# A change to a kernel

A Trainium2 kernel in raw Bass. Each change is traced through the code before it is run; then its result is given, and at the end why.

## The inputs

From the reference program:

~~~python
D_MODEL = 1024
BATCH = 1
SEQ = 512
DEPTH = 1
CTX_LEN = 256
GRID_W = 64
D_MIX = D_MODEL
RW_WIDTH = D_MIX // 2
RW_HEAD = 64
RW_HEADS = RW_WIDTH // RW_HEAD
DECAY_LORA = 64
AAA_LORA = 64
MLA_WIDTH = D_MIX - RW_WIDTH
MLA_HEADS = 8
QK_NOPE = 64
QK_ROPE = 32
QK_DIM = QK_NOPE + QK_ROPE
V_HEAD = MLA_WIDTH // MLA_HEADS
Q_LORA = 384
KV_LORA = 256
AXIS_DIM = QK_ROPE // 2
ROPE_THETA = 10000.0
Q_BLOCK = 128
NORM_EPS = 1e-6
LNX_EPS = 64e-5
ATTN_SCALE = QK_DIM ** -0.5
N_SHIFT = 3 * RW_WIDTH + 2 * DECAY_LORA + 2 * AAA_LORA
MLA_LAT = Q_LORA + KV_LORA + QK_ROPE
D_IN = N_SHIFT + RW_WIDTH + MLA_LAT + MLA_WIDTH
SPLITS = (N_SHIFT, N_SHIFT + RW_WIDTH, N_SHIFT + RW_WIDTH + MLA_LAT)
DEPTH_2 = 4
N_MIXERS = 3
HEAD_DIM = 64
MIX_WIDTH = D_MODEL
A_HEADS = 16
A_KV_HEADS = 4
A_GROUP = A_HEADS // A_KV_HEADS
A_IN = A_HEADS * HEAD_DIM + 2 * A_KV_HEADS * HEAD_DIM + MIX_WIDTH
B_HEADS = MIX_WIDTH // HEAD_DIM
WIN_H = 8
WIN_W = 16
C_HEADS = MIX_WIDTH // (2 * HEAD_DIM)
def setup_inputs(seed=0):
    out = dict(first_inputs(seed))
    for name, value in second_inputs(seed + 1).items():
        if name != "x":
            out[name + "_2"] = value
    return out
def setup_inputs(seed=0):
    import zlib
    import numpy as np
    out = dict(_drawn_inputs(seed))
    spreads = {}
    factors = {'ada_b': 3.98,
     'norm_g': 3.642,
     'rw_w2': 8.0,
     'rw_a0': 8.0,
     'rw_kk': 7.687,
     'rw_ka': 8.0,
     'rw_lnx_g': 8.0,
     'rw_lnx_b': 8.0,
     'mla_q_norm_g': 8.0,
     'mla_kv_norm_g': 8.0,
     'mla_w_uq': 4.961,
     'norm_g_2': 8.0,
     'ada_b_2': 7.901,
     'a_q_g_2': 8.0,
     'a_k_g_2': 8.0,
     'b_q_g_2': 8.0,
     'b_k_g_2': 8.0,
     'b_rpb_2': 8.0,
     'c_q_g_2': 8.0,
     'c_k_g_2': 8.0,
     'c_lam_q1_2': 64.0,
     'c_lam_k1_2': 64.0,
     'c_lam_q2_2': 7.788,
     'c_lam_k2_2': 22.007,
     'c_subln_g_2': 8.0}
    for name, (base, spread) in spreads.items():
        noise = np.random.default_rng([zlib.crc32(name.encode()), seed]).standard_normal(out[name].shape)
        drawn = base * np.exp(spread * noise) if base else spread * noise
        out[name] = jnp.asarray(drawn.astype(out[name].dtype))
    for name, factor in factors.items():
        out[name] = (out[name] * factor).astype(out[name].dtype)
    return out
~~~

## The kernel

This version passes the check below. Parts that the changes do not touch are left out, as marked.

~~~python
import math
from dataclasses import dataclass
from contextlib import ExitStack, contextmanager
import numpy as np
import concourse.bass as bass
from concourse import mybir
F32 = mybir.dt.float32
ALU = mybir.AluOpType
ACT = mybir.ActivationFunctionType
AX = mybir.AxisListType.X
P = 128
D = 1024
KT = D // P
SEQ, CTX = 512, 256
XT, CT = SEQ // P, CTX // P
NT = XT + CT
TOK = SEQ + CTX
GRID = 64
EPS = 1e-6
WCOLS = 512
# ... lines 21 to 23 left out
CH = 64
# ... lines 25 to 28 left out
Q_LORA, KV_LORA, QK_ROPE, QK_NOPE = 384, 256, 32, 64
# ... lines 30 to 62 left out
def shape_rope(axis):
# ... lines 64 to 66 left out
    row, col = (tok // GRID).astype(np.float32), (tok % GRID).astype(np.float32)
# ... lines 68 to 74 left out
    both = np.stack([c, s]).reshape(2, NT, P, 4 * n)
    return np.ascontiguousarray(both.transpose(2, 0, 1, 3))
def shape_window():
    col, key = np.arange(P) % QCOLS, np.arange(KCOLS)[None]
# ... lines 79 to 84 left out
def wide(ap, axis, n):
    a = ap.unsqueeze(axis)
    shape = list(a.shape)
    shape[axis] = n
    return a.broadcast_to(shape)
QCOLS, KCOLS, SPAN = 16, 32, 48
# ... lines 91 to 93 left out
class Counter:
    def __init__(self, sem):
        self.sem, self.base, self.count = sem, 0, 0
    def tick(self, n=1):
        self.count += n
        return self.sem, n
    def now(self):
        return self.sem, self.count
    def at(self, n):
        return self.sem, self.base + n
class Weights:
# ... lines 105 to 109 left out
        self.through = []
# ... lines 111 to 116 left out
    def send(self, sync, used=None):
        until = min((self.next if used is None else used) + self.SLOTS, len(self.chunks))
        while self.sent < until:
            n = self.sent
            src, rows, width = self.chunks[n]
            if n >= self.SLOTS:
                for semaphore, count in self.through[n - self.SLOTS]:
                    sync.wait_ge(semaphore, count)
# ... lines 125 to 127 left out
    def send_next(self, sync):
        src, rows, width = self.chunks[self.sent]
        for semaphore, count in self.through[self.sent - self.SLOTS]:
            sync.wait_ge(semaphore, count)
        dst = self.slots[self.sent % self.SLOTS][:, 0:rows * width].rearrange("p (k n) -> p k n", k=rows)
        sync.dma_start(dst, src).then_inc(self.loaded[self.sent % self.SLOTS].sem, 16)
        self.sent += 1
    def get(self, eng, again=None):
# ... lines 136 to 138 left out
        _, rows, width = self.chunks[n]
# ... lines 140 to 148 left out
        self.psum = self.stack.enter_context(nc.psum_tensor("psum", [P, 8 * 512], F32))
# ... lines 150 to 156 left out
    def bank(self, i, n=1):
        return self.psum[:, 512 * i:512 * (i + n)]
# ... lines 159 to 233 left out
    last = {}
# ... lines 235 to 243 left out
        last[v] = done
# ... lines 245 to 251 left out
def mod_operands(pr, dve, silu_w, pick, block, step, chunks=1):
# ... lines 253 to 259 left out
    at = 2 * (chunks - 1 - c)
# ... lines 261 to 266 left out
def mod_columns(pe, ps, rows, pick):
    n = pick.shape[1]
    for f in range(4):
        last = pe.matmul(ps[:, n * f:n * f + n], rows[:, P * f:P * f + P], pick[:, :], start=True, stop=True)
    return last
# ... lines 272 to 276 left out
def begin_stage(pr, out_t, bias_col, g_col):
# ... lines 278 to 282 left out
    with pr.stage() as (block, local):
        silu_w, pick = local("silu_wide", [P, KT, 32]), local("pick_rows", [P, 2])
# ... lines 285 to 293 left out
        def _(pe):
# ... lines 295 to 311 left out
            def columns(c):
                pe.wait_ge(*copied.at(c + 1))
                mod_columns(pe, sums(c), rows[:, c % 2, :], pick).then_inc(*turned.tick())
# ... lines 315 to 335 left out
        def _(act):
# ... lines 337 to 345 left out
            def move(i):
                act.wait_ge(*flipped.at(i + 1))
                act.activation(out_t[:, 4:KT, P * i:P * i + P],
                               pr.bank(2 * (i % 2) + 1).rearrange("p (f t) -> p f t", f=4), ACT.Copy).then_inc(*moved_a.tick())
            def copy_rows(c):
# ... lines 351 to 353 left out
                act.activation(rows[:, c % 2, :], pr.bank(4 + c % 2), ACT.Copy).then_inc(*copied.tick())
# ... lines 355 to 433 left out
def layer_in_stage(pr, layer, kind, ctx_out, q_t, k_t, v_s, z_s, follow=None):
# ... lines 435 to 442 left out
    units = []
# ... lines 444 to 468 left out
    with pr.stage() as (block, local):
# ... lines 470 to 473 left out
        at = 2 * WCOLS + (2 * NT * 64 if rope else 2 * 64)
# ... lines 475 to 492 left out
        def a_block(p, row, col):
            return pr.h_t[:, KH * col:KH * col + KH, P * (2 * p + row):P * (2 * p + row) + P]
# ... lines 495 to 605 left out
        def _(act):
            zs = 0
            def move(j):
# ... lines 609 to 620 left out
                act.activation(dst, src, ACT.Copy).then_inc(*moved.tick())
            def take_first(x):
# ... lines 623 to 625 left out
                act.activation(p1, part_of(2 * (plain + x), 0), ACT.Copy).then_inc(*p1_out.tick())
            def read_unit(i):
                nonlocal zs
                c, ck, part, t = units[i]
                wait_projected(act, i + 1)
                if ck in ("q", "k", "kv"):
# ... lines 632 to 636 left out
                    if ck == "kv":
                        act.activation(v_s[:, t, 0:256], ps(i)[:, 256:512], ACT.Copy)\
                            .then_inc(*v_copied.tick())
                elif ck == "v":
                    act.activation(v_dst(t, part), ps(i), ACT.Copy).then_inc(*v_copied.tick())
                else:
                    if zs >= 2:
                        act.wait_ge(*z_gated.at(zs - 1))
                    act.activation(z_s[:, t, WCOLS * part:WCOLS * part + WCOLS], ps(i)[:, :], ACT.Copy, scale=0.5)
                    act.activation(tanh_z[:, zs % 2, :], ps(i)[:, :], ACT.Tanh, scale=0.5).then_inc(*z_read.tick())
                    zs += 1
# ... lines 648 to 674 left out
        def _(pool):
# ... lines 676 to 712 left out
            def right_sums(c, piece):
                w = pr.weights.get(pool, w_next + c)
                ks = slice(2 * (piece // 4), 2 * (piece // 4) + 2)
                hs = slice(KH + 2 * (piece // 4), KH + 2 * (piece // 4) + 2)
# ... lines 717 to 761 left out
        def _(dve):
            steps = 0
            zs = 0
# ... lines 765 to 840 left out
            def gate_of(i):
                nonlocal zs
                c, ck, part, t = units[i]
                dve.wait_ge(*z_read.at(zs + 1))
                zv = z_s[:, t, WCOLS * part:WCOLS * part + WCOLS]
                dve.scalar_tensor_tensor(zv, tanh_z[:, zs % 2, :], 1.0, zv, ALU.add, ALU.mult)\
                    .then_inc(*z_gated.tick())
                zs += 1
# ... lines 849 to 932 left out
def pair_units(pairs):
    units, groups = [], []
    for pair in pairs:
        tiles, group = pair["tiles"], len(groups)
        if pair["joined"]:
            for x in range(2):
                units.append(dict(group=group, at=2 * P * x, joined=True, rows=64, tiles=tiles[2 * x:2 * x + 2]))
        else:
            for x, tile in enumerate(tiles):
                units.append(dict(group=group, at=P * x, joined=False, **tile))
        groups.append(dict(dst=pair["dst"], last=len(units) - 1, z=[t["z"] for t in tiles]))
    return units, groups
def pair_attention(pr, local, pairs, next_mod, spare=None, entry=None):
    (scored, maxed, exped, filled, taken_a, taken_v, summed, scaled, mixed, finished, operands) = (
        pr.counter(s) for s in (
            "at_scored", "at_maxed", "at_exped", "at_turned", "at_moved_a", "at_moved_v", "at_chained", "at_weighted",
            "at_mixed", "at_stored", "mod_operands"))
# ... lines 950 to 952 left out
    units, groups = pair_units(pairs)
    n, n_pairs = len(units), len(units) // 2
    by_rows = units[0]["rows"] == 64
    SIDE, OUT = pr.bank(6), pr.bank(7)
    rows_at = {(2 * c + 2 if n_pairs > 12 else c): c for c in range(6 if next_mod else 0)}
    columns_at = max(rows_at, default=-2) + 1
    gates_at = {g["last"] // 2: x for x, g in enumerate(groups)}
# ... lines 960 to 966 left out
    gate_t = local("gate_t", [P, SEQ])
# ... lines 968 to 970 left out
    if next_mod:
        mod_rows = local("mod_rows", [P, WCOLS])
        silu_w, pick = local("silu_wide", [P, KT, 42]), local("pick_rows", [P, 12])
# ... lines 974 to 983 left out
    def blocks_of(i):
        if joined(i):
            return [(m, CTX * t + P * kt) for m in range(2) for kt in range(2) for t in range(2)]
        kts = range(units[i]["keys"] // P)
        if i % 2:
            return [(m, P * kt) for m in (1, 0) for kt in kts]
        return [(m, P * kt) for kt in kts for m in range(2)]
# ... lines 991 to 1001 left out
    def tensor(pe, part):
# ... lines 1003 to 1005 left out
        def score(i, m, a, b):
            unit = units[i]
            if joined(i):
                tile = unit["tiles"][a // CTX]
                return pe.matmul(score_at(i, m)[:, a:b], tile["q"][m], tile["k"][m], start=True, stop=True)
            return pe.matmul(score_at(i, m)[:, a:b], unit["q"][m], unit["k"][m][:, a:b], start=True, stop=True)
        def score_pair(p):
            c, d = 2 * p, 2 * p + 1
            if joined(c):
                for i in (c, d):
                    if p:
                        wait_taken(p - 1, i - c if joined(2 * p - 1) else 2 * (i - c))
                    for a in range(0, SEQ, CTX):
                        for m in (1, 0):
                            last = score(i, m, a, a + CTX)
# ... lines 1021 to 1061 left out
        def side_free(p):
            before = [c for at, c in rows_at.items() if at < p]
            if before:
                pe.wait_ge(*rows_taken.at(max(before) + 1))
            if 0 <= columns_at < p:
                pe.wait_ge(*columns_out.at(1))
        def turn_pair(p):
            a, b = 2 * p, 2 * p + 1
            blocks = [prob[:, i % 2, m, at:at + P] for i in (a, b) for m, at in blocks_of(i)]
            zs = groups[gates_at[p]]["z"] if p in gates_at else []
            def wait_gates():
                pe.wait_ge(*scaled.at(b))
                if gates_at[p]:
                    pe.wait_ge(*finished.at(gates_at[p]))
                side_free(p)
            pe.wait_ge(*exped.at(2 * a + 2))
            low = [turn_bank(0, x // 8)[:, 64 * (x % 8):64 * (x % 8) + 64] for x in range(len(blocks))]
            high = [turn_bank(1, x // 8)[:, 64 * (x % 8):64 * (x % 8) + 64] for x in range(len(blocks))]
            low += [SIDE[:, 64 * x:64 * x + 64] for x in range(len(zs))]
            high += [OUT[:, 256 + 64 * x:256 + 64 * x + 64] for x in range(len(zs))]
            for x, block in enumerate(blocks + zs):
# ... lines 1083 to 1090 left out
                pe.transpose(low[x], block[0:64, :], pr.eye[0:64, 0:64])
                last = pe.transpose(high[x], block[64:128, :], pr.eye[64:128, 64:128])
                if x < len(blocks) and x % 8 == 7:
                    last.then_inc(*filled.tick())
            if zs:
                last.then_inc(*gates_turned.tick())
        def do_mix(i):
            unit = units[i]
            wait_taken(i // 2, steps(i // 2) - 1 if i % 2 else steps(i // 2) - 2)
            if unit["at"] == 0 and unit["group"]:
                pe.wait_ge(*finished.at(unit["group"]))
            if i % 2 == 0 and i // 2 in gates_at:
                pe.wait_ge(*gate_out.at(gates_at[i // 2] + 1))
            if joined(i):
                for kt in range(2):
                    for m in range(2):
                        x = turned_at(i, m, P * kt)
                        last = pe.matmul(OUT[64 * m:64 * m + 64, unit["at"]:unit["at"] + CTX], unit["tiles"][0]["v"][m][kt],
                                         prob_t[:, x:x + 2, :].rearrange("p x q -> p (x q)"), start=(kt == 0), stop=(kt == 1))
# ... lines 1110 to 1112 left out
            for kt in range(kts):
                for m in range(2):
                    last = pe.matmul(OUT[64 * m:64 * m + 64, unit["at"]:unit["at"] + P], unit["v"][m][kt],
                                     prob_t[:, turned_at(i, m, P * kt), :], start=(kt == 0), stop=(kt == kts - 1))
            last.then_inc(*mixed.tick())
        def wait_gates_out(p):
            done = [x for at, x in gates_at.items() if at <= p]
# ... lines 1120 to 1140 left out
        for p in range(n_pairs):
# ... lines 1142 to 1150 left out
            if p == columns_at:
                side_free(p)
                wait_gates_out(p)
                mod_columns(pe, SIDE[:, 0:48], mod_rows, pick).then_inc(*columns_done.tick())
    def scalar(act, part):
        def do_exp(i, m):
            act.wait_ge(*maxed.at(2 * i + 2 - m))
            if i >= 2:
                act.wait_ge(*filled.at(steps_before(i // 2 - 1) + steps(i // 2 - 1) - (0 if i % 2 else 1)))
            if joined(i):
                for t in range(2):
                    cols, x = slice(CTX * t, CTX * t + CTX), 2 * m + t
# ... lines 1163 to 1169 left out
        def take_step(p, e):
            act.wait_ge(*filled.at(steps_before(p) + e + 1))
# ... lines 1172 to 1174 left out
            act.activation(dst, src, ACT.Copy).then_inc(*taken_a.tick())
        def take_gate(group):
            if group:
                act.wait_ge(*finished.at(group))
            act.wait_ge(*gates_turned.at(group + 1))
            by_halves = gate_t[:, :].rearrange("p (x h q) -> p h x q", h=2, q=64)
            act.activation(by_halves[:, 0, :, :], SIDE[:, 0:256].rearrange("p (x q) -> p x q", q=64), ACT.Copy)
            act.activation(by_halves[:, 1, :, :], OUT[:, 256:512].rearrange("p (x q) -> p x q", q=64), ACT.Copy)\
# ... lines 1183 to 1190 left out
        for p in range(n_pairs):
            if 0 <= columns_at == p - 1:
                act.wait_ge(*columns_done.at(1))
                act.activation(pr.mod_sums[:, :, :].rearrange("p (c f) v -> p c f v", c=6),
                               SIDE[:, 0:48].rearrange("p (f c v) -> p c f v", c=6, v=2), ACT.Copy)\
# ... lines 1196 to 1204 left out
    def vector(dve, part, beside_second=None):
# ... lines 1206 to 1216 left out
        def do_inverse(i):
# ... lines 1218 to 1220 left out
            sums = slice(0, 4 if joined(i) else 2)
            dve.reciprocal(inv[:, i % 4, sums], total[:, i % 4, sums]).then_inc(*summed.tick())
        def take_step(p, e):
            dve.wait_ge(*filled.at(steps_before(p) + e + 1))
# ... lines 1225 to 1228 left out
        def finish(group):
            dve.wait_ge(*mixed.at(groups[group]["last"] + 1))
            dve.wait_ge(*gate_out.at(group + 1))
            dst = groups[group]["dst"]
            out, gate = OUT, gate_t[:, :]
            if units[groups[group]["last"]]["joined"]:
                out, gate = (x.rearrange("p (j q) -> p j q", j=2) for x in (out, gate))
            dve.tensor_tensor(dst, out, gate, ALU.mult).then_inc(*finished.tick())
# ... lines 1237 to 1242 left out
        for p in range(n_pairs):
# ... lines 1244 to 1256 left out
            if p == 0:
                if beside_second:
                    beside_second()
                if next_mod:
                    mod_operands(pr, dve, silu_w, pick, 1, operands, 6)
                do_inverse(0)
                do_inverse(1)
            if p in rows_at:
                c = rows_at[p]
                dve.wait_ge(*rows_done.at(c + 1))
                mod_take(dve, mod_rows[:, :], SIDE, c, rows_taken.at(max(c, 1))).then_inc(*rows_taken.tick())
        finish(len(groups) - 1)
# ... lines 1269 to 1312 left out
def window_pairs(q_t, k_t, v_s, v_mixed, z_s):
    pairs = []
    for j in range(8):
        rows = [slice(64 * m, 64 * m + 64) for m in range(2)]
        head = [slice(64 * (2 * j + m), 64 * (2 * j + m + 1)) for m in range(2)]
        tiles = [dict(window=None, keys=CTX, q=[q_t[s, j, P * t:P * t + P] for s in rows],
# ... lines 1319 to 1321 left out
        pairs.append(dict(pair=j, tiles=tiles, dst=q_t[:, j, SEQ:TOK], shape=lambda x: x))
    for j in range(8):
        rows = [slice(64 * m, 64 * m + 64) for m in range(2)]
        head = [slice(64 * (2 * j + m), 64 * (2 * j + m + 1)) for m in range(2)]
        tiles = []
        for t in range(XT):
# ... lines 1328 to 1338 left out
            tiles.append(dict(window=WINDOW_KIND[t], keys=2 * CTX, q=qs, k=ks, v=vs, z=z_s[:, t, P * j:P * j + P]))
        dst = q_t[:, j, 0:SEQ].rearrange("p (r t c) -> p t r c", t=XT, c=QCOLS)
        pairs.append(dict(pair=j, tiles=tiles, dst=dst,
                          shape=lambda x: x.rearrange("p (t r c) -> p t r c", t=XT, c=QCOLS)))
    return pairs
def window_attention(pr, local, entry, q_t, k_t, v_s, z_s):
    (scored, biased, maxed, exped, filled, emptied, summed, scaled, mixed, finished, operands) = (
        pr.counter(s) for s in (
            "at_scored", "at_weighted", "at_maxed", "at_exped", "at_turned", "at_moved_a", "at_chained",
            "at_combined", "at_mixed", "at_stored", "mod_operands"))
# ... lines 1349 to 1351 left out
    scratch = pr.h_t[:, :, :].rearrange("p k t -> p (k t)")
    v_mixed = scratch[:, 0:3 * D].rearrange("p (t n) -> p t n", t=3)
    prob_t = scratch[:, 3 * D:5 * D].rearrange("p (u h x q) -> p u h x q", u=2, h=2, x=8)
    pairs = window_pairs(q_t, k_t, v_s, v_mixed, z_s)
    units, groups = [], []
    for pair in pairs:
        for col, tile in enumerate(pair["tiles"]):
            units.append(dict(group=len(groups), pair=pair["pair"], col=col, last=col == len(pair["tiles"]) - 1, **tile))
# ... lines 1360 to 1366 stand in the diff
        return units[i]["keys"] // P
    fills = {}
    for i in range(n + 1):
        if i < n:
            fills["probs", i] = len(fills) + 1
        if i and units[i - 1]["last"]:
            fills["gate", units[i - 1]["group"]] = len(fills) + 1
        if i == mod_cols_at:
            fills["mod_cols"] = len(fills) + 1
    def biased_by(i):
# ... lines 1377 to 1385 stand in the diff
    raw = entry.late[1][:, 0:16 * SPAN].rearrange("p (m r c) -> p m r c", m=2, r=8)
    window = local("window", [P, 3 * KCOLS + 2])
    neg_max = local("neg_max", [P, 4, 2])
    total = local("total", [P, 4, 2])
    inv = local("inv_total", [P, 4, 2])
    mod_rows = entry.late[0][:, WCOLS:2 * WCOLS]
    silu_w, pick = local("silu_wide", [P, KT, 42]), local("pick_rows", [P, 12])
    def table(x):
# ... lines 1394 to 1396 left out
    def beside(i, m):
        return pr.bank(2 * (i % 3) + m)[:, CTX:2 * CTX]
    def turned(i, half):
        return pr.bank(2 * (i % 3) + half)[:, 0:CTX * kts(i) // 2]
    def prob_of(i, m):
        return prob2[:, i % 2, :] if m else prob[:, i % 3, :]
    def tensor(pe, part):
        def wait_taken(i):
            pe.wait_ge(*emptied.at(fills["probs", i]))
        def do_score(i):
            if i >= 3:
                wait_taken(i - 3)
            sizes = [CTX] if i < first_x else [P, P, CTX]
# ... lines 1410 to 1421 left out
                    mod_row_sums(pe, beside(i, m), silu_w, w[:, :, 256 * m:256 * m + 256], rows_at[i], 6)\
                        .then_inc(*scored.tick())
                pr.weights.release(scored.at(2 * i + 2))
        def do_turn(i, group=None):
            zs = [] if group is None else groups[group]["z"]
            blocks = []
            if i < n:
                pe.wait_ge(*exped.at(2 * i + 2))
# ... lines 1430 to 1440 stand in the diff
                    last.then_inc(*low_turned.tick())
                if zs and blocks and x == len(low) - 1:
                    last.then_inc(*filled.tick())
                if not blocks:
                    continue
                if x == len(blocks):
                    pe.wait_ge(*low_turned.at(group + 1))
                last = pe.transpose(high[x][0], high[x][1][64:128, :], pr.eye[64:128, 64:128])
                if x == len(low) - 1:
                    last.then_inc(*filled.tick())
            if not blocks:
                pe.wait_ge(*low_turned.at(group + 1))
                for to, z in high:
                    last = pe.transpose(to, z[64:128, :], pr.eye[64:128, 64:128])
                last.then_inc(*filled.tick())
        def do_mix(i):
            group, col = units[i]["group"], units[i]["col"]
# ... lines 1458 to 1468 stand in the diff
            entry.scores(pe)
            do_score(0)
            do_score(1)
            return
        for i in range(n + 1):
            do_turn(i, units[i - 1]["group"] if i and units[i - 1]["last"] else None)
            if i == 0:
                entry.second_place(pe)
            if i + 2 < n:
                do_score(i + 2)
            if i == 1:
                entry.all_places(pe)
            if i >= 1:
# ... lines 1482 to 1489 stand in the diff
            old = i - 2 if m else i - 3
            if old >= 0:
                act.wait_ge(*filled.at(fills["probs", old]))
            act.activation(prob_of(i, m)[:, 0:units[i]["keys"]], score(i, m), ACT.Exp, bias=neg_max[:, i % 4, m:m + 1],
                           accum_out=total[:, i % 4, m:m + 1]).then_inc(*exped.tick())
        def take_turned(i):
            act.wait_ge(*filled.at(fills["probs", i]))
            if i >= 2:
                act.wait_ge(*mixed.at(i - 1))
            count = 2 * kts(i)
            both = pr.bank(2 * (i % 3), 2).rearrange("p (h x q) -> p h x q", h=2, q=64)
            dst, src = prob_t[:, i % 2, :, 0:count, :], both[:, :, 0:count, :]
            act.activation(dst, src, ACT.Copy).then_inc(*emptied.tick())
        def take_gate(group):
            act.wait_ge(*filled.at(fills["gate", group]))
            if group:
# ... lines 1506 to 1512 stand in the diff
                do_exp(i, 0)
                do_exp(i, 1)
            return
        if part == "between":
            take_turned(0)
            return
        for i in range(n + 1):
            if 1 <= i < n:
                take_turned(i)
            if 1 <= i and units[i - 1]["last"]:
                take_gate(units[i - 1]["group"])
# ... lines 1524 to 1530 stand in the diff
                do_exp(i + 2, 1)
    def vector(dve, part, beside_second=None):
        def do_max(i, m):
            dve.wait_ge(*scored.at(2 * i + m + 1))
            if i >= first_x:
                dve.wait_ge(*masked.at(2 * table_of(i) + m + 1))
                near = score(i, m)[:, 0:256]
                dve.tensor_tensor(near, near, table(table_of(i))[:, m, :], ALU.add).then_inc(*biased.tick())
                dve.wait_ge(*biased.at(biased_by(i) + m - 1))
            last = dve.tensor_reduce(neg_max[:, i % 4, m:m + 1], score(i, m), AX, ALU.max, negate=True)
            if i in rows_at:
                half = slice(256 * m, 256 * m + 256)
                last = mod_take(dve, mod_rows[:, half], beside(i, m), rows_at[i], maxed.at(2 * i - 2))
            last.then_inc(*maxed.tick())
        def do_inverse(i):
            dve.wait_ge(*exped.at(2 * i + 2))
            if i >= 4:
                dve.wait_ge(*scaled.at(i - 3))
            dve.reciprocal(inv[:, i % 4, :], total[:, i % 4, :]).then_inc(*summed.tick())
        def finish(group):
# ... lines 1551 to 1557 stand in the diff
            dve.tensor_scalar(v_mixed[:, x, cols], v_s[:, x, cols], late[:, 0:1], None, ALU.mult)\
                .then_inc(*picked.tick())
            dve.wait_ge(*picked.at(2 * x + at // WCOLS + 1))
            dve.scalar_tensor_tensor(v_mixed[:, x, cols], v_s[:, x + 1, cols], late[:, 1:2], v_mixed[:, x, cols],
                                     ALU.mult, ALU.add).then_inc(*blended.tick())
        if part == "first":
            for i in range(2):
                do_max(i, 0)
                do_max(i, 1)
            mod_operands(pr, dve, silu_w, pick, 1, operands, 6)
# ... lines 1568 to 1570 left out
        for i in range(n + 1):
# ... lines 1572 to 1580 left out
            if i >= 1 and units[i - 1]["last"]:
                finish(units[i - 1]["group"])
    def gpsimd(pool):
# ... lines 1584 to 1606 left out
        for i in range(n):
# ... lines 1608 to 1613 left out
            if i >= first_x and table_of(i) + 3 < 24 and units[i]["col"] != 2:
                mask_table(table_of(i) + 3)
    def sync(sp, part):
# ... lines 1617 to 1632 left out
        for i in range(n):
            if i >= first_x and units[i]["col"] == 0 and units[i]["pair"] < 7:
# ... lines 1635 to 1648 left out
def out_homes(local, tiles, z_s, k_t, v_s):
# ... lines 1650 to 1652 left out
    wide_keys = k_t.shape[1] == KT
# ... lines 1654 to 1663 left out
def out_sevens(pr, tiles, m_t, homes):
# ... lines 1665 to 1668 left out
    left = [left[:, place] for place in ((1, 0, 2) if len(tiles) == NT else (0, 1))]
# ... lines 1670 to 1681 left out
    def block(p, row, col):
        t = tiles[2 * p + 1 - row]
        return m_t[:, KH * col:KH * col + KH, P * t:P * t + P]
# ... lines 1685 to 1732 left out
    def take_first(act, x):
# ... lines 1734 to 1736 left out
        act.activation(p1, part(unit(x) + 1, 0), ACT.Copy).then_inc(*p1_out.tick())
# ... lines 1738 to 1757 left out
def layer_out_stage(pr, m_t, z_s, k_t, v_s):
# ... lines 1759 to 1762 left out
    with pr.stage() as (block, local):
        delta = local("delta", [P, 2, WCOLS])
        gate = local("gate", [P, D])
        sevens = out_sevens(pr, list(range(XT)), m_t, out_homes(local, range(XT), z_s, k_t, v_s))
        @block.tensor
        def _(pe):
            for f in range(KT):
                col = pr.modulation[:, 16 + f, 0:1]
                last = pe.transpose(pr.bank(0, 2)[:, P * f:P * f + P], col.broadcast_to([P, P]), pr.eye[:, :])
# ... lines 1772 to 1786 left out
        def _(act):
            act.wait_ge(*spread.at(1))
            act.activation(gate[:, :], pr.bank(0, 2), ACT.Copy).then_inc(*gates_copied.tick())
# ... lines 1790 to 1792 left out
        def _(dve):
            def gate_of(u):
                c, t = divmod(u, XT)
                cols = slice(WCOLS * c, WCOLS * c + WCOLS)
# ... lines 1797 to 1799 left out
                dve.tensor_tensor(delta[:, u % 2, :], pr.bank(4 + u % 4), gate[:, cols], ALU.mult).then_inc(*gated.tick())
# ... lines 1801 to 1821 left out
        def _(sync):
            pr.weights.send(sync)
            for u in range(2 * XT):
                c, t = divmod(u, XT)
                cols = slice(WCOLS * c, WCOLS * c + WCOLS)
# ... lines 1827 to 1832 left out
def out_norm_stage(pr, tiles, m_t, bias_col, g_col, next_bank, columns=False, ctx_2=False):
# ... lines 1834 to 1846 left out
    with pr.stage() as (block, local):
        delta = local("delta", [P, 2, WCOLS])
        gate = local("gate", [P, 2, D])
# ... lines 1850 to 1862 left out
        def _(pe):
# ... lines 1864 to 1874 left out
            for v in range(gates):
                for f in range(KT):
                    col = pr.modulation[:, 16 + f, v:v + 1]
                    last = pe.transpose(pr.bank(2 * v, 2)[:, P * f:P * f + P], col.broadcast_to([P, P]), pr.eye[:, :])
# ... lines 1879 to 1907 left out
        def _(act):
# ... lines 1909 to 1924 left out
            for v in range(gates):
                last = act.activation(gate[:, v, :], pr.bank(2 * v, 2), ACT.Copy)
# ... lines 1927 to 1946 left out
        def _(dve):
# ... lines 1948 to 1974 left out
            for c in range(2):
                for i, t in enumerate(tiles):
                    v = 0 if t < XT else 1
                    cols = slice(WCOLS * c, WCOLS * c + WCOLS)
# ... lines 1979 to 1981 left out
                    dve.tensor_tensor(delta[:, u % 2, :], pr.bank(4 + u % 4), gate[:, v, cols], ALU.mult)\
# ... lines 1983 to 1999 left out
        def _(pool):
# ... lines 2001 to 2005 left out
            def root_of(j):
                c = slice(j, j + 1)
# ... lines 2008 to 2014 left out
            for c in range(2):
                for i, t in enumerate(tiles):
                    cols = slice(WCOLS * c, WCOLS * c + WCOLS)
# ... lines 2018 to 2023 left out
                    if c == 1:
                        if ctx_2:
                            f = slice(i, i + 1)
# ... lines 2027 to 2057 left out
def late_turns(pr, tiles, o_s, z_s, m_t, head_norm, square):
# ... lines 2059 to 2076 left out
    def scalar_move(act, k):
        t = tiles[k]
        act.wait_ge(*turned.at(k + 1))
        act.activation(m_t[:, :, P * t:P * t + P], pr.bank(banks[k], 2).rearrange("p (f t) -> p f t", f=KT), ACT.Copy,
# ... lines 2081 to 2099 left out
def out_seven_stage(pr, tiles, m_t, z_s, k_t, v_s, bias_col, g_col, next_bank, columns=False, turns=None):
# ... lines 2101 to 2111 left out
    with pr.stage() as (block, local):
        delta = local("delta", [P, 2, WCOLS])
        gate = local("gate", [P, 2, D])
# ... lines 2115 to 2126 left out
        def _(pe):
# ... lines 2128 to 2138 left out
            for v in range(2):
                for f in range(KT):
                    col = pr.modulation[:, 16 + f, v:v + 1]
                    last = pe.transpose(pr.bank(2 * v, 2)[:, P * f:P * f + P], col.broadcast_to([P, P]), pr.eye[:, :])
# ... lines 2143 to 2177 left out
        def _(act):
# ... lines 2179 to 2197 left out
            for v in range(2):
                last = act.activation(gate[:, v, :], pr.bank(2 * v, 2), ACT.Copy)
# ... lines 2200 to 2214 left out
        def _(dve):
            def gate_of(u):
# ... lines 2217 to 2221 left out
                dve.tensor_tensor(delta[:, u % 2, :], pr.bank(4 + u % 4), gate[:, v, WCOLS * c:WCOLS * c + WCOLS],
# ... lines 2223 to 2284 left out
        def _(pool):
# ... lines 2286 to 2290 left out
            def add(u):
                c, i = divmod(u, n)
                cols = slice(WCOLS * c, WCOLS * c + WCOLS)
# ... lines 2294 to 2298 left out
            def root_of(j):
                c = slice(j, j + 1)
# ... lines 2301 to 2342 left out
def first_block(pr):
    a = pr.args
    with ExitStack() as st:
        def buf(name, shape):
            return st.enter_context(pr.nc.sbuf_tensor(name, shape, F32))
# ... lines 2348 to 2358 left out
        at = 2 * NC * CH + NC * HEAD + XC * HEAD
        lnx = kept[:, at:at + 2 * PAIRS * HEAD].rearrange("p (i q f) -> p i q f", i=2, q=PAIRS)
        with ExitStack() as inner:
            def ibuf(name, shape):
                return inner.enter_context(pr.nc.sbuf_tensor(name, shape, F32))
# ... lines 2364 to 2383 left out
def shift_stage(pr, us, gate_s, masks, lora_w, ones, lnx, b):
# ... lines 2385 to 2394 left out
    KH, HALF, CHALF = KT // 2, SEQ // 2, CTX // 2
# ... lines 2396 to 2403 left out
    def c_ps(q, r):
        return pr.bank(4 * (q % 2) + 2 + r)[:, 0:CTX]
# ... lines 2406 to 2410 left out
    def w_block(w, q, row, col):
        at = P * ((2 * q + row) % 4)
        return w[:, KH * col:KH * col + KH, at:at + P]
    def t_block(row, h):
        ks = slice(KH * row, KH * row + KH)
# ... lines 2416 to 2423 left out
    silu_w, pick, MOD = b["silu_w"], b["pick"], pr.bank(7)
# ... lines 2425 to 2436 left out
    with pr.stage() as (block, local):
# ... lines 2438 to 2479 left out
        def _(act):
            def gate(f):
# ... lines 2482 to 2486 left out
                act.activation(gate_s[:, g, :], gate_s[:, g, :], ACT.Copy, scale=0.5).then_inc(*tanhed.tick())
            act.wait_ge(*cleared.at(1))
            for r in range(2):
                act.wait_ge(*projected.at(r + 1))
                act.activation(padded[:, r, 1:1 + SEQ], x_ps(0, r), ACT.Copy).then_inc(*copied.tick())
# ... lines 2492 to 2540 left out
        def _(dve):
# ... lines 2542 to 2569 left out
            def gate(f):
# ... lines 2571 to 2681 left out
        at = 5 * big + small * i
        b[name] = work[:, at:at + small].rearrange("p (d c t) -> p d c t", d=2, c=XC)
    at = 0
# ... lines 2685 to 2694 left out
def rwkv_prepare_stage(pr, p, us, lora, ones, b, lnx, gate_s, mix_t, latent):
# ... lines 2696 to 2714 left out
    units = LATENTS[p]
    lat = [x for x, u in enumerate(units) if u[0] != "z"]
    width = {"q": Q_LORA, "kv": KV_LORA}
    columns = {"q": Q_LORA, "kv": KV_LORA + QK_ROPE, "z": RW}
    chunk_at = {"q": 1, "kv": 2, "z": 0 if p == 0 else 3}
    finished = [x for x, u in enumerate(units)
# ... lines 2721 to 2726 left out
    silu_w, pick = b["silu_w"], b["pick"]
# ... lines 2728 to 2740 left out
    with pr.stage() as (block, local):
# ... lines 2742 to 2746 left out
        def _(act):
# ... lines 2748 to 2768 left out
            def take(x):
# ... lines 2770 to 2772 left out
                if kind == "z":
                    act.activation(latent["z" if p else "z_early"][t], ps, ACT.Copy, scale=0.5).then_inc(*z_read.tick())
# ... lines 2775 to 2791 left out
                act.activation(rows[:, x % 2, 0:w], ps[:, 0:w], ACT.Copy, scale=root[:, x % 2, :]).then_inc(*normed.tick())
# ... lines 2793 to 2803 left out
            if p == 0:
                act.activation(gate_rows[:, 0, :], pr.bank(7), ACT.Copy).then_inc(*mod_copied.tick())
            exponentials(0)
            if p == 0:
                act.wait_ge(*mod_multiplied.at(1))
                act.activation(gate_rows[:, 1, :], pr.bank(1), ACT.Copy).then_inc(*mod_copied.tick())
# ... lines 2810 to 2836 left out
        def _(pe):
# ... lines 2838 to 2939 left out
            if p == 0:
                for c in range(2):
                    mod_columns(pe, gate_sums[:, 8 * c:8 * c + 8], gate_rows[:, c, :], pick).then_inc(*mod_turned.tick())
# ... lines 2943 to 3053 left out
def rwkv_core_stage(pr, p, masks, b):
    multiplied, turned, taken_v, taken_a, begun, identity, added_eye, levelled, begun_mirrored = (
        pr.counter(n) for n in ("mm_multiplied", "mm_turned", "mm_taken_v", "mm_taken_a", "iv_prepared", "mm_identity",
                                "mm_added_eye", "mm_levelled", "mm_mirrored"))
# ... lines 3058 to 3063 left out
    groups = [("b", 1, None), ("b", 0, 0), ("b", 0, 1), ("k", 1, None), ("k", 0, 0), ("k", 0, 1)]
# ... lines 3065 to 3085 left out
    orders = [order_of(0), order_of(1)]
    def nth(n, d):
        return 2 * n + d + 1
    with pr.stage() as (block, local):
# ... lines 3090 to 3111 left out
        W, S, Y, U = 0, 2, 4, 6
        X, B = 0, 2
        @block.tensor
        def _(pe):
# ... lines 3116 to 3146 left out
            def products(bank, lhs, rhs, i, half=None):
# ... lines 3148 to 3150 left out
                width = CH if half is None else CH // 2
# ... lines 3152 to 3349 left out
        def _(act):
            def take_n(g):
# ... lines 3352 to 3355 left out
                act.activation(out, pair_ps(g, 0), ACT.Copy).then_inc(*taken_a.tick())
# ... lines 3357 to 3369 left out
            for i, (li, m, bi) in enumerate(steps):
# ... lines 3371 to 3375 left out
                act.activation(x_s[:, d, a:e, :], step_ps(X + i % 2, e - a, CH), ACT.Copy).then_inc(*x_out.tick())
            for n in range(CC, NC):
                for d in range(2):
                    act.wait_ge(*y_done.at(nth(n - CC, d)))
                    act.activation(b["y"][:, d, orders[d][n], :], scan_ps(Y, d), ACT.Copy).then_inc(*y_out.tick())
# ... lines 3381 to 3432 left out
        pair_attention_stage(pr, pairs, next_mod=True, spare=kept)
# ... lines 3434 to 3443 left out
    units = [("q", t) for t in range(XT)] + [("kv", t) for t in range(NT)]
# ... lines 3445 to 3665 left out
    units = []
# ... lines 3667 to 3676 left out
def diff_attention(pr, local, entry, layer, units, o_s, z_s, m_t, head_norm):
    (scored, maxed, exped, filled, emptied, inverted, ratioed, combined, mixed, stored, operands) = (
        pr.counter(s) for s in (
            "at_scored", "at_maxed", "at_exped", "at_turned", "at_moved_a", "at_chained", "at_weighted", "at_combined",
            "at_mixed", "at_stored", "mod_operands"))
# ... lines 3682 to 3686 left out
    TURN, OUT = pr.bank(6), pr.bank(7)
    steps = range(-2, n + 1)
    mod_rows_at = {8 * c + 6: c for c in range(6)}
    mod_cols_at = max(mod_rows_at, default=-4) + 1
# ... lines 3691 to 3696 left out
    fills = {}
# ... lines 3698 to 3716 left out
    mod_rows, square = entry.tail[:, 2 * TOK:2 * TOK + WCOLS], entry.rows[:, 2 * TOK:2 * TOK + WCOLS]
    silu_w, pick = local("silu_wide", [P, KT, 42]), local("pick_rows", [P, 12])
# ... lines 3719 to 3735 left out
    def tensor(pe, part):
# ... lines 3737 to 3746 left out
        def do_turn(i, g):
# ... lines 3748 to 3750 left out
            if at > 1:
                pe.wait_ge(*emptied.at(at - 1))
# ... lines 3753 to 3755 left out
            last.then_inc(*filled.tick())
        def do_mix(i):
            if i:
                pe.wait_ge(*stored.at(i))
            for kt in range(kts(i)):
                if kt % 4 == 0:
                    pe.wait_ge(*emptied.at(fills["probs", i, kt // 4]))
# ... lines 3763 to 3780 left out
        for i in range(n + 1):
# ... lines 3782 to 3801 left out
            if i in mod_rows_at:
                w = pr.weights.get(pe)
                at = fills["mod_rows", mod_rows_at[i]]
                pe.wait_ge(*emptied.at(at - 1))
                pe.wait_ge(*operands.at(2))
                mod_row_sums(pe, TURN, silu_w, w, mod_rows_at[i], 6).then_inc(*filled.tick())
                pr.weights.release(filled.at(at))
            if i == mod_cols_at:
                pe.wait_ge(*emptied.at(fills["mod_cols"] - 1))
                mod_columns(pe, TURN[:, 0:48], mod_rows, pick).then_inc(*filled.tick())
    def scalar(act, part):
        def do_exp(i, m):
            keys = units[i]["keys"]
            act.wait_ge(*maxed.at(2 * i + m + 1))
            if m == 0 and i >= 3:
                act.wait_ge(*filled.at(fills["probs", i - 3, parts(i - 3) - 1]))
# ... lines 3818 to 3824 left out
        def take_turned(i, g):
            act.wait_ge(*filled.at(fills["probs", i, g]))
# ... lines 3827 to 3829 left out
            act.activation(prob_t[:, i % 2, a:b, :], TURN[:, 0:P * (b - a)].rearrange("p (x q) -> p x q", q=P),
                           ACT.Copy).then_inc(*emptied.tick())
        def take_out(i):
            act.wait_ge(*mixed.at(i + 1))
            act.activation(o_s[:, units[i]["tile"], P * units[i]["head"]:P * units[i]["head"] + P], out_ps(i),
                           ACT.Copy, scale=inv[:, i % 4, 0:1]).then_inc(*stored.tick())
# ... lines 3836 to 3843 left out
        for i in range(n + 1):
# ... lines 3845 to 3855 left out
            if i == mod_cols_at:
                act.wait_ge(*filled.at(fills["mod_cols"]))
                act.activation(pr.mod_sums[:, :, :].rearrange("p (c f) v -> p c f v", c=6),
                               TURN[:, 0:48].rearrange("p (f c v) -> p c f v", c=6, v=2), ACT.Copy)\
                    .then_inc(*emptied.tick())
# ... lines 3861 to 3863 left out
    def vector(dve, part, beside_second=None):
# ... lines 3865 to 3904 left out
        for i in range(n + 1):
# ... lines 3906 to 3916 left out
            if i in mod_rows_at:
                c = mod_rows_at[i]
                dve.wait_ge(*filled.at(fills["mod_rows", c]))
                mod_take(dve, mod_rows[:, :], TURN, c, emptied.at(fills["mod_rows", max(c - 1, 0)]))\
                    .then_inc(*emptied.tick())
# ... lines 3922 to 3993 left out
    pr = Program(nc, args, out)
    a = args
    pr.X = pr.keep("x_tiles", [P, NT, D])
    pr.h_t = pr.keep("h_t", [P, KT, TOK])
    pr.par = pr.keep("params", [P, NPARAM])
    pr.eye = pr.keep("eye", [P, P])
    pr.silu_c = pr.keep("silu_c", [P, 32])
    pr.mu_self = pr.keep("mu_self", [P, SHIFT_TILES])
    pr.half_w0a0 = pr.keep("half_w0a0", [P, 16])
    pr.one_ka = pr.keep("one_ka", [P, 4])
    pr.ones = pr.keep("ones_column", [P, 2])
    pr.mod_sums = pr.keep("mod_sums", [P, 24, 2])
    pr.modulation = pr.keep("modulation", [P, 24, 2])
    pr.norm_scale = pr.keep("norm_scale", [P, 8, 2])
    pr.lam = pr.keep("lam", [P, 8])
    pr.rpb_pad = nc.dram_tensor("rpb_pad", [16 * 15 * P], F32)
    pr.x_aside = nc.dram_tensor("x_aside", [P, NT * D], F32)
    pr.rpb_wide = nc.dram_tensor("rpb_wide", [16 * 15 * QCOLS * SPAN], F32)
    pr.weights = Weights(pr)
# ... lines 4013 to 4027 left out
    at = 3 * RW
    w, a = x[..., at:at + 128], x[..., at + 128:at + 256]
    both = np.concatenate([w[..., 0:64], a[..., 0:64], w[..., 64:128], a[..., 64:128]], -1)
# ... lines 4031 to 4063 left out
~~~

## The check

Each version is built for the chip and then run in the instruction-level simulator with its race detector on. The run must end, and the outputs must be finite and agree with the reference within bounds. A version can fail by a data race, a semaphore race, a deadlock, NaN or inf, wrong values, a read of memory that it has not written, or a refusal by the build. The simulator fills memory that was never written with NaN and refuses most reads of bytes that still belong to an earlier tile.

## Change 1, to the kernel above

~~~diff
--- before.py
+++ after.py
@@ -1360,7 +1360,6 @@
         groups.append(dict(dst=pair["dst"], shape=pair["shape"], last=len(units) - 1, z=[t["z"] for t in pair["tiles"]]))
     n = len(units)
     first_x = min(i for i, u in enumerate(units) if u["window"] is not None)
-    SPARE, OUT = pr.bank(6), pr.bank(7)
     rows_at = {4 + 2 * c: c for c in range(6)}
     mod_cols_at = max(rows_at)
     def kts(i):
@@ -1377,9 +1376,14 @@
         return 2 * sum(u["window"] is not None for u in units[:i + 1])
     def table_of(i):
         return 3 * units[i]["pair"] + units[i]["window"]
-    spare_users = sorted(at for what, at in fills.items() if what[0] == "gate" or what == "mod_cols")
-    def before(at):
-        return emptied.at(max((x for x in spare_users if x < at), default=0))
+    mod_group = units[mod_cols_at - 1]["group"]
+    def out_bank(group):
+        return pr.bank(7 - group % 2)
+    def gate_bank(group):
+        return pr.bank(6 + group % 2)
+    def copied_out(group):
+        at = fills["gate", group]
+        return emptied.at(fills["mod_cols"] if group == mod_group else at)
     final_unit = {table_of(i): i for i in range(first_x, n)}
     prob, prob2 = local("prob", [P, 3, 2 * CTX]), entry.free[:, 0:4 * CTX].rearrange("p (u k) -> p u k", u=2)
     gate_t = entry.late[0][:, 0:SEQ]
@@ -1430,11 +1434,13 @@
                 blocks = [prob_of(i, m)[:, P * kt:P * kt + P] for kt in range(kts(i)) for m in range(2)]
             if zs:
                 pe.wait_ge(*scaled.at(groups[group]["last"] + 1))
-                pe.wait_ge(*before(fills["gate", group]))
-            low = [(SPARE[:, 64 * x:64 * x + 64], z) for x, z in enumerate(zs)]
+                if group:
+                    pe.wait_ge(*finished.at(group))
+                gate = gate_bank(group)
+            low = [(gate[:, 64 * x:64 * x + 64], z) for x, z in enumerate(zs)]
             low += [(turned(i, 0)[:, 64 * x:64 * x + 64], block) for x, block in enumerate(blocks)]
             high = [(turned(i, 1)[:, 64 * x:64 * x + 64], block) for x, block in enumerate(blocks)]
-            high += [(SPARE[:, CTX + 64 * x:CTX + 64 * x + 64], z) for x, z in enumerate(zs)]
+            high += [(gate[:, CTX + 64 * x:CTX + 64 * x + 64], z) for x, z in enumerate(zs)]
             for x in range(len(low)):
                 last = pe.transpose(low[x][0], low[x][1][0:64, :], pr.eye[0:64, 0:64])
                 if x == len(zs) - 1:
@@ -1458,11 +1464,11 @@
             if i == first_x:
                 pe.wait_ge(*blended.at(6))
             if col == 0 and group:
-                pe.wait_ge(*finished.at(group))
+                pe.wait_ge(*copied_out(group - 1))
             wait_taken(i)
             for kt in range(kts(i)):
                 for m in range(2):
-                    last = pe.matmul(OUT[64 * m:64 * m + 64, P * col:P * col + P], units[i]["v"][m][kt],
+                    last = pe.matmul(out_bank(group)[64 * m:64 * m + 64, P * col:P * col + P], units[i]["v"][m][kt],
                                      prob_t[:, i % 2, :, 2 * kt + m, :], start=(kt == 0), stop=(kt == kts(i) - 1))
             last.then_inc(*mixed.tick())
         if part == "first":
@@ -1482,8 +1488,8 @@
                 do_mix(i - 1)
             if i == mod_cols_at:
                 pe.wait_ge(*maxed.at(2 * max(rows_at) + 2))
-                pe.wait_ge(*before(fills["mod_cols"]))
-                mod_columns(pe, SPARE[:, 0:48], mod_rows, pick).then_inc(*filled.tick())
+                pe.wait_ge(*emptied.at(fills["gate", mod_group]))
+                mod_columns(pe, gate_bank(mod_group)[:, 0:48], mod_rows, pick).then_inc(*filled.tick())
     def scalar(act, part):
         def do_exp(i, m):
             act.wait_ge(*maxed.at(2 * i + m + 1))
@@ -1506,7 +1512,7 @@
                 act.wait_ge(*finished.at(group))
             count = len(groups[group]["z"])
             act.activation(gate_t[:, 0:P * count].rearrange("p (x h q) -> p h x q", h=2, q=64),
-                           SPARE.rearrange("p (h x q) -> p h x q", h=2, q=64)[:, :, 0:count, :], ACT.Copy)\
+                           gate_bank(group).rearrange("p (h x q) -> p h x q", h=2, q=64)[:, :, 0:count, :], ACT.Copy)\
                 .then_inc(*emptied.tick())
         if part == "first":
             for i in range(2):
@@ -1524,7 +1530,7 @@
             if i == mod_cols_at:
                 act.wait_ge(*filled.at(fills["mod_cols"]))
                 act.activation(pr.mod_sums[:, :, :].rearrange("p (c f) v -> p c f v", c=6),
-                               SPARE[:, 0:48].rearrange("p (f c v) -> p c f v", c=6, v=2), ACT.Copy)\
+                               gate_bank(mod_group)[:, 0:48].rearrange("p (f c v) -> p c f v", c=6, v=2), ACT.Copy)\
                     .then_inc(*emptied.tick())
             if i + 2 < n:
                 do_exp(i + 2, 0)
@@ -1551,7 +1557,7 @@
             dve.wait_ge(*mixed.at(groups[group]["last"] + 1))
             dve.wait_ge(*emptied.at(fills["gate", group]))
             width, shape = P * len(groups[group]["z"]), groups[group]["shape"]
-            dve.tensor_tensor(groups[group]["dst"], shape(OUT[:, 0:width]), shape(gate_t[:, 0:width]), ALU.mult)\
+            dve.tensor_tensor(groups[group]["dst"], shape(out_bank(group)[:, 0:width]), shape(gate_t[:, 0:width]), ALU.mult)\
                 .then_inc(*finished.tick())
         def mix_values(x, at):
             cols, late = slice(at, at + WCOLS), window[:, 3 * KCOLS:3 * KCOLS + 2]
~~~

### Trace

1. The diff, hunk by hunk.
- Names `SPARE` (bank 6) and `OUT` (bank 7) go.
- `spare_users` and `before` go. `mod_group`, `out_bank(g)` = 7 - g%2, `gate_bank(g)` = 6 + g%2 and `copied_out(g)` arrive; the last is a count on `emptied`.
- `do_turn`: the gate transposes go to `gate_bank(group)`, after `finished.at(group)` when group > 0, in place of `before(...)`.
- `do_mix`: the first column of a group waits on `copied_out(group - 1)` in place of `finished.at(group)`, and writes `out_bank(group)`.
- PE's `mod_cols`: waits `emptied.at(fills["gate", mod_group])` and writes `gate_bank(mod_group)[:, 0:48]`.
- `take_gate`, the ACT read of the mod columns, and `finish` read the new banks.

2. Numbers. The context pairs give groups 0 to 7 with `z=[t["z"] for t in pair["tiles"]]`; `first_x` falls on the first windowed unit. The tile loop over CT is partly left out; with two tiles each, the context units are 0 to 15. Window groups 8 to 15 loop `for t in range(XT)`, four tiles, units 16 to 47, so n = 48. `rows_at` has keys 4, 6, ..., 14, so `mod_cols_at` = 14. `units[13]` has col 1 and is the last of group 6, so `mod_group` = 6. Its gate entry therefore exists, and `fills` at i = 14 takes probs 14, gate 6, mod_cols in that order.

3. Does ACT tick `emptied` in the order of `fills`? In iteration i it runs `take_turned(i)`, `take_gate`, then the `mod_cols` block; `take_turned(0)` runs in the "between" part. Each ticks once. The n-th tick is therefore fill n, and `emptied.at(fills[...])` means that this copy is complete. A single engine ticks it, so no other increment can meet the wait.

4. First trips, banks. Gate 0 is turned at i = 2 into bank 6, while mixes 0 and 1 (i = 1 and 2) write bank 7. These are the banks that the removed names gave group 0, so what the entry work did with banks 6 and 7 meets the same first users. At i = 3, `do_mix(2)` (group 1, col 0) writes bank 6. Can ACT still be reading gate 0 there? `copied_out(0)` is `emptied.at(fills["gate", 0])`, the tick on the very ACT read of `gate_bank(0)`. Closed.

5. At i = 4 gate 1 is transposed into bank 7. Can DVE still be reading OUT of group 0 there? The guard `pe.wait_ge(*finished.at(group))` with group 1 needs the tick of `finish(0)`, whose `tensor_tensor` reads `out_bank(0)` = 7. It stands before both `low` and `high` loops. `finish(0)` itself waits `mixed.at(2)`, so PE's mixes had landed too. The read is over before the overwrite.

6. Middle trip, general g. Users of one bank run in the chain: out(g-1), gate(g), out(g+1), gate(g+2). Out(g-1) to gate(g) is ordered by `finished.at(g)`; gate(g) to out(g+1) by `copied_out(g)`. While PE mixes group g into bank 7 - g%2, ACT copies gate g from the other bank, and DVE may still read out(g-1) in that other bank. ACT's read of gate g against DVE's read of out(g-1), same bank: ACT waits for gate g's `filled`, which PE issues after `finished.at(g)`; `take_gate` also waits `finished.at(group)` itself. So two engines never meet in a bank × quadrant, the collision that the Trainium skill's PSUM page describes.

7. Row tiles. The PSUM page says two TensorE writes from different row tiles into one bank collide. Low z transposes use rows 0:64 and high z use rows 64:128 in the gate bank; `pe.wait_ge(*low_turned.at(group + 1))` still stands between, both when blocks exist and at i == n. Mixes into that bank are separated by an ACT or DVE completion, as in step 6. Nothing else in the loop writes banks 6 or 7: `turned`, `beside` use `2 * (i % 3)` plus 0 or 1, banks 0 to 5.

8. Accumulation bits. Could a transpose or `mod_columns` with `start=True` clear bits between kt = 0 and the last kt of a mix? `do_mix` issues all kt and m without another write between, and m = 0 and m = 1 take separate quadrants. Earlier columns of the group hold finished data, and clearing bits leaves data alone. Stale gate data in the columns that a mix writes is overwritten by kt = 0's start.

9. The mod columns at i = 14. PE: `do_turn(14, 6)` puts gate 6 into bank 6, `do_mix(13)` writes bank 7, then the wait on emptied gate 6, then `mod_columns` into bank 6 columns 0 to 47. ACT reads them at its i = 14 after `filled.at(fills["mod_cols"])`. The next user of bank 6 is out(7), first at `do_mix(14)` in i = 15: `copied_out(6)` picks `fills["mod_cols"]` since group == mod_group. Were it the gate count, the mix could overwrite the columns; the conditional prevents that. Gate 7 goes to bank 7 after `finished.at(7)`.

10. Deadlock? Gate g now needs `finished.at(g)` in iteration last(g)+1 of PE. The removed code needed the same count earlier, before the first mix of g. `finish(g-1)` needs mixed last(g-1) and emptied gate g-1, both from PE's iteration last(g-1)+1, which lies earlier. `copied_out(g-1)` needs ACT's `take_gate(g-1)`, which needs PE's do_turn of the iteration before and `finished.at(g-1)`, which PE's gate had already required. At mod columns, ACT's preceding work needs fills and mixes already issued, and `finished.at(6)`, which PE's gate 6 had already required. No cycle appears.

11. The removed `finished` wait before col 0: did it guard more than OUT? `prob_t` is guarded by `wait_taken` and ACT's `mixed.at(i - 1)`; `gate_t` by ACT's `finished`. The destination in `q_t` is written by `finish` after the group's own scores are consumed; the wait in `do_mix` had no part there.

12. Last trip. At i = 48, gate 15 goes to bank 7 after `finished.at(15)`, mix 47 goes to bank 6, and `finish(15)` reads bank 6 and `gate_t`. Operands stay legal: one PSUM input for DVE, fp32 throughout, a whole bank rearranged as before. Widths: 4 × 64 low plus 256 + 4 × 64 = 512 columns, exactly one bank. Whether a left-out line still names `SPARE` or `OUT` cannot be settled here; the printed lines of `window_attention` name neither any longer.

13. Weighing. Every alternation of a bank has a completion wait. The riskiest new access is the first mix of group 7 into bank 6 over the mod columns, closed by `emptied.at(fills["mod_cols"] if group == mod_group else at)`. The forecast is that the version passes.

Verdict before the run: it passes the check (chance of passing: 89 in 100).

### Result

The version passed the check. It also gave the right result on a Trainium2 chip.

## Why change 1 passed

A near version failed with a data race:

~~~text
PsumBankConflict: PSUM bank conflict (core 0): DVE READ(psum) and the earlier PE WRITE(psum) both use PSUM bank 7, partitions 0-31, and nothing orders them: the earlier instruction is PE instruction #9175 and engine DVE is only synchronized with PE instructions through #9162.
Prior Instruction I-17992 :  PE Matmult out=[dt.float32@psum_set+3840:[[4096, 64], [1, 128]]] in=[dt.float32@h_t_set+3200:[[6144, 128], [512, 2], [1, 64]], dt.float32@v_l1_set+5248:[[6144, 128], [1, 64]]] start_tensor_calc=False stop_tensor_calc=True tile_size=(128, 64) tile_position=(0, 0) 
[cut]
~~~

From that version to this one (the hunks that bear on the fault; 5 others are left out):

~~~diff
--- before.py
+++ after.py
@@ -1378,19 +1377,12 @@
     def table_of(i):
         return 3 * units[i]["pair"] + units[i]["window"]
-    def place(group):
-        if len(groups[group]["z"]) == XT:
-            return slice(0, SEQ)
-        return slice(CTX * (group % 2), CTX * (group % 2) + CTX)
-    def gate_before(group):
-        if group and place(group) == slice(0, SEQ):
-            return emptied.at(fills["gate", group - 1])
-        if group >= 2:
-            return emptied.at(fills["gate", group - 2])
-    def mixed_before(group):
-        if group and place(group) == slice(0, SEQ):
-            return finished.at(group)
-        if group >= 2:
-            return finished.at(group - 1)
-    mod_place = place(units[mod_cols_at - 1]["group"] + 1)
+    mod_group = units[mod_cols_at - 1]["group"]
+    def out_bank(group):
+        return pr.bank(7 - group % 2)
+    def gate_bank(group):
+        return pr.bank(6 + group % 2)
+    def copied_out(group):
+        at = fills["gate", group]
+        return emptied.at(fills["mod_cols"] if group == mod_group else at)
     final_unit = {table_of(i): i for i in range(first_x, n)}
     prob, prob2 = local("prob", [P, 3, 2 * CTX]), entry.free[:, 0:4 * CTX].rearrange("p (u k) -> p u k", u=2)
@@ -1474,11 +1464,10 @@
             if i == first_x:
                 pe.wait_ge(*blended.at(6))
-            if col == 0 and group >= 2:
-                pe.wait_ge(*mixed_before(group))
-            out = OUT[:, place(group)]
+            if col == 0 and group:
+                pe.wait_ge(*copied_out(group - 1))
             wait_taken(i)
             for kt in range(kts(i)):
                 for m in range(2):
-                    last = pe.matmul(out[64 * m:64 * m + 64, P * col:P * col + P], units[i]["v"][m][kt],
+                    last = pe.matmul(out_bank(group)[64 * m:64 * m + 64, P * col:P * col + P], units[i]["v"][m][kt],
                                      prob_t[:, i % 2, :, 2 * kt + m, :], start=(kt == 0), stop=(kt == kts(i) - 1))
             last.then_inc(*mixed.tick())
@@ -1565,6 +1557,6 @@
             dve.wait_ge(*mixed.at(groups[group]["last"] + 1))
             dve.wait_ge(*emptied.at(fills["gate", group]))
-            shape = groups[group]["shape"]
-            dve.tensor_tensor(groups[group]["dst"], shape(OUT[:, place(group)]), shape(gate_t[:, place(group)]), ALU.mult)\
+            width, shape = P * len(groups[group]["z"]), groups[group]["shape"]
+            dve.tensor_tensor(groups[group]["dst"], shape(out_bank(group)[:, 0:width]), shape(gate_t[:, 0:width]), ALU.mult)\
                 .then_inc(*finished.tick())
         def mix_values(x, at):
~~~

The easiest place to break is bank 7, or now bank 6, while DVE finishes one group and PE already mixes the next. `return pr.bank(7 - group % 2)` puts neighbouring groups in different banks. Before PE reuses the bank of group g-1's output, for gate g, it waits `pe.wait_ge(*finished.at(group))`. Before it mixes group g over gate g-1, it waits `pe.wait_ge(*copied_out(group - 1))`, which for the mod group is the later `fills["mod_cols"]` count.

The near version kept one `OUT` and gave context groups its two halves through `place(group)`. For a context group g from 2 on, its `mixed_before` asked only `finished.at(group - 1)`, that is, the finish of group g-2; group 1 skipped the wait altogether (`if col == 0 and group >= 2`). The message's PE write, `psum_set+3840`, is 7·512 + 256: column 256 of bank 7, where the half of an odd context group begins. The DVE read is cut off; it is likely a `finish` reading bank 7.

The deciding rule, in the message and in the Trainium skill's PSUM page, is that two engines conflict by bank × 32-partition quadrant, so disjoint columns do not help. The near version on a chip is not run.

The trace in hindsight. The forecast was right. Step 6 decided it, with steps 4, 5 and 9 closing each handover of a bank; the counts there recount correctly: gate 6 in bank 6, mix 13 in bank 7, mix 14 in bank 6. Step 7's "Nothing else" passes over `mod_columns`, which writes bank 6 at i = 14 and which step 9 orders. Step 7's "Nothing else in the loop writes banks 6 or 7" rested on left-out lines: `score`, `entry.second_place` and `entry.all_places` run there, and their bodies are not printed. Step 2's two context tiles also rested on left-out lines; the near diff's `CTX`-wide places for them agree. The result settles step 12's doubt that a left-out line still names `SPARE` or `OUT`, and step 10's search for a cycle.

To carry over. When a change lets one engine fill PSUM while another still reads the previous group's result, check the bank and the partitions, not the columns, and find the completion wait before each reuse of a bank, including side users such as the mod columns.
